# A change to a kernel

A Trainium2 kernel in raw Bass. Each change is traced through the code before it is run; then its result is given, and at the end why.

## The inputs

From the reference program:

~~~python
D_MODEL = 1024
BATCH = 1
SEQ = 512
DEPTH = 1
MEM_LEN = 256
EPS = 1e-6
CONV_WIDTH = 4
SSD_EXPAND = 2
SSD_WIDTH = SSD_EXPAND * D_MODEL
SSD_HEAD_DIM = 64
SSD_HEADS = SSD_WIDTH // SSD_HEAD_DIM
SSD_GROUPS = 4
SSD_STATE = 128
SSD_CHUNK = 128
SSD_CONV_CH = SSD_WIDTH + 2 * SSD_GROUPS * SSD_STATE
LRU_WIDTH = 3 * D_MODEL // 2
LRU_BLOCKS = 16
LRU_BLOCK = LRU_WIDTH // LRU_BLOCKS
LRU_C = 8.0
MEM_HEADS = 4
MEM_HEAD_DIM = D_MODEL // MEM_HEADS
N_BRANCH = 3
SPLIT_POINTS = (
    SSD_WIDTH,
    SSD_WIDTH + SSD_CONV_CH,
    SSD_WIDTH + SSD_CONV_CH + SSD_HEADS,
    SSD_WIDTH + SSD_CONV_CH + SSD_HEADS + LRU_WIDTH,
    SSD_WIDTH + SSD_CONV_CH + SSD_HEADS + 2 * LRU_WIDTH,
    SSD_WIDTH + SSD_CONV_CH + SSD_HEADS + 2 * LRU_WIDTH + D_MODEL,
)
IN_WIDTH = SSD_WIDTH + SSD_CONV_CH + SSD_HEADS + 2 * LRU_WIDTH + D_MODEL + N_BRANCH * D_MODEL
_first_inputs = first_inputs
_narrow_inputs = first_inputs
CHUNK = 64
NEG = -1e30
FOX_HEAD_DIM = 64
def setup_inputs(seed=0):
    out = dict(first_inputs(seed))
    for name, value in second_inputs(seed + 1).items():
        if name != "x":
            out[name + "_2"] = value
    return out
def setup_inputs(seed=0):
    import zlib
    import numpy as np
    out = dict(_drawn_inputs(seed))
    spreads = {}
    factors = {'mem_2': 8.0,
     'g_norm_2': 8.0,
     'g_mem_norm_2': 8.0,
     'g_final_2': 24.03,
     'b_forget_2': 200.0,
     'b_merge_2': 42.122,
     'w_mem_kv_2': 8.0,
     'lam_re_2': 64.0,
     'lam_im_2': 64.0,
     'log_step_2': 64.0,
     's5_b_re_2': 64.0,
     's5_b_im_2': 64.0,
     's5_c_re_2': 64.0,
     's5_c_im_2': 64.0,
     's5_d_2': 4.412,
     'w_glu_2': 8.0,
     'b_glu_2': 200.0,
     'w_proj_fox_2': 3.396,
     'w_proj_s5_2': 4.0,
     'w_proj_mem_2': 8.0}
    for name, (base, spread) in spreads.items():
        noise = np.random.default_rng([zlib.crc32(name.encode()), seed]).standard_normal(out[name].shape)
        drawn = base * np.exp(spread * noise) if base else spread * noise
        out[name] = __import__('jax').numpy.asarray(drawn.astype(out[name].dtype))
    for name, factor in factors.items():
        out[name] = (out[name] * factor).astype(out[name].dtype)
    return out
~~~

## The kernel

This version passes the check below. Parts that the changes do not touch are left out, as marked.

~~~python
import concourse.bass as bass
from concourse import mybir
from contextlib import ExitStack
P = 128
SEQ, MEM, DM = 512, 256, 1024
KT = DM // P
CH, NCH = 128, SEQ // 128
EPS = 1e-6
SLOTS, RAW = 4, 2
SQRT_2_OVER_PI = 0.7978845608028654
XBC_T, Z_T, LRU_T, MEMKV_T = 24, 16, 12, 16
B_DT = 0
# ... lines 13 to 23 left out
PCOLS = [("norm_g", 8), ("conv_w", 4 * 24), ("conv_b", 24), ("ssd_d", 16), ("ssd_g", 16),
# ... lines 25 to 27 left out
         ("log_step", 24), ("s5_d", 6), ("b_glu", 6), ("b_forget", 1)]
# ... lines 29 to 33 left out
B_FL = B_END1
B_UG = B_FL + 1
B_FOX = B_UG + 12
B_GLU = B_FOX + 24
B_KV2 = B_GLU + 6
B_QG = B_KV2 + 8
B_M2 = B_QG + 8
B_OUT2 = B_M2 + 6 * KT
B_END = B_OUT2 + KT
# ... lines 43 to 48 stand in the diff
    f32, f32r = mybir.dt.float32, mybir.dt.float32r
    ALU, ACT, AX = mybir.AluOpType, mybir.ActivationFunctionType, mybir.AxisListType
    mult, add, sub, vmin, vmax = ALU.mult, ALU.add, ALU.subtract, ALU.min, ALU.max
    ctx = ExitStack()
    with ctx:
        ctx.enter_context(nc.sbuf_tensor("arena", [P, ARENA // 4], f32))
        def at(name, shape, kb, dt=f32):
            size = 4
            for s in shape[1:]:
                size *= s
            assert kb * 1024 + size <= ARENA, (name, kb, size)
            return nc.alloc_sbuf_tensor_at(name, shape, dt, offset=BASE + int(kb * 1024))
        def sem(name):
            return ctx.enter_context(nc.semaphore(name))
        h_hi, h_lo = at("h_hi", [P, KT, SEQ], 0, f32r), at("h_lo", [P, KT, SEQ], 16, f32r)
        raw = at("raw", [P, RAW, KT * P], 32)
        w_hi, w_lo = at("w_hi", [P, SLOTS, KT, P], 40, f32r), at("w_lo", [P, SLOTS, KT, P], 56, f32r)
        pcol = at("pcol", [P, NPC], 72)
        ones = at("ones", [P, P], 74.5)
        ident = at("ident", [P, P], 75)
        tril = at("tril", [P, P], 75.5)
        negm = at("negm", [P, P], 76)
        small = at("small", [P, 512], 76.5)
        tmp = [at(f"tmp{i}", [P, SEQ], 79 + 2 * i) for i in range(6)]
        tmp_r = at("tmp_r", [P, SEQ], 91, f32r)
        REG = 93
# ... lines 75 to 111 left out
        fq, fk = at("fq", [P, 6, SEQ], REG + 24), at("fk", [P, 6, SEQ], REG + 36)
        fv = at("fv", [P, NCH, 6 * P], REG + 48)
        fg = at("fg", [P, 6, SEQ], REG + 60)
# ... lines 115 to 118 left out
        cf = at("cf", [P, 4, 2, 32], REG + 82)
        v_tmp = at("v_tmp", [P, SEQ], REG + 83)
        sc5 = at("sc5", [P, 20, 24], REG + 112)
        sum_f = at("sum_f", [P, SEQ], REG + 98)
# ... lines 123 to 133 stand in the diff
        m2_hi, m2_lo = at("m2_hi", [P, KT, MEM], REG + 56, f32r), at("m2_lo", [P, KT, MEM], REG + 64, f32r)
        yn_hi, yn_lo = at("yn_hi", [P, 4, SEQ], REG + 56, f32r), at("yn_lo", [P, 4, SEQ], REG + 64, f32r)
        gm = at("gm", [P, 4, SEQ], REG + 72)
        q2 = at("q2", [P, 4, SEQ], REG + 80)
# ... lines 138 to 141 left out
        bank = [ctx.enter_context(nc.psum_tensor(f"bank{i}", [P, SEQ], f32)) for i in range(8)]
        acc = bank[0:2]
        p_gate, p_x, p_bc, p_y, p_off, p_st = bank[2], bank[2], bank[3:5], bank[5], bank[6], bank[7]
        p_norm = bank[7]
# ... lines 146 to 149 left out
        consts_ready, hi_ready, lo_ready, block_done, acc_free = (
            sem(n) for n in ("consts_ready", "hi_ready", "lo_ready", "block_done", "acc_free"))
# ... lines 152 to 174 left out
        x2_ready, x2_kept, nu_ready, enu_ready, f_ready = (
            sem(n) for n in ("x2_ready", "x2_kept", "nu_ready", "enu_ready", "f_ready"))
        acc_read, step_ready, t_exp, tables_ready = (
            sem(n) for n in ("acc_read", "step_ready", "t_exp", "tables_ready"))
        s5_loaded, fpt_dve, u_cur_ready, address_step2 = (sem(n) for n in ("s5_loaded", "fpt_dve", "u_cur_ready", "address_step2"))
# ... lines 180 to 184 left out
        fz_ready, fcur_ready, fm_ready, fs_mm, fmx_ready, fe_ready, fn_ready, fp_tr, fpt_ready, fo_mm, fo_ready = (
            sem(n) for n in ("fz_ready", "fcur_ready", "fm_ready", "fs_mm", "fmx_ready", "fe_ready", "fn_ready",
# ... lines 187 to 194 left out
        class Steps:
            def __init__(self, eng, own):
                self.eng, self.own, self.n, self.turn = eng, own, 0, 0
            def __call__(self, ins):
                ins.then_inc(self.own, 1)
                self.n += 1
                self.eng.wait_ge(self.own, self.turn + self.n)
            def loop(self, count, steps, body):
                first = self.n
                with self.eng.Fori(0, count) as i:
                    self.turn = i * steps
                    body(i)
                assert self.n - first == steps, f"{self.own}: {self.n - first} steps in a turn, not {steps}"
                self.turn, self.n = 0, first + count * steps
        def made(eng, ins, what, value):
            ins.then_inc(what, 1)
            eng.wait_ge(what, value)
        def col(name, j=0, rows=P):
            return pcol[0:rows, bass.ds(j + PC[name], 1)]
        def col12(name):
            return pcol[:, PC[name]:PC[name] + 12]
        def score(h, t):
# ... lines 217 to 222 stand in the diff
        @block.sync
        def _(sp):
            sp.dma_start(x_t[:], A["x_t"]).then_inc(x_loaded, 16)
            sp.dma_start(pcol[:], A["pcol"]).then_inc(par_loaded, 16)
            for b in range(RAW):
                sp.dma_start(raw[:, b], A["wstream"][b]).then_inc(raw_ready[b], 16)
            def two_blocks(i):
                for r in range(RAW):
                    sp.wait_ge(lo_ready, i * RAW + (r + 1))
                    sp.dma_start(raw[:, r], A["wstream"][bass.ds(i * RAW + (RAW + r), 1)].rearrange("o p c -> (o p) c")
                                 ).then_inc(raw_ready[r], 16)
            with sp.Fori(0, (B_END - RAW) // RAW) as i:
                two_blocks(i)
            for b in range(B_END - (B_END - RAW) % RAW, B_END):
# ... lines 237 to 240 left out
        def _(pool):
            step = Steps(pool, s_pool)
            step(pool.memset(ones[:], 1.0))
            step(pool.memset(negm[:], 0.0))
            step(pool.affine_select(out=ident[:], in_=ones[:], compare_op=ALU.is_equal, fill=0.0, base=0,
                                    pattern=[[-1, P]], channel_multiplier=1))
            step(pool.affine_select(out=tril[:], in_=ones[:], compare_op=ALU.is_ge, fill=0.0, base=0,
                                    pattern=[[1, P]], channel_multiplier=-1))
            made(pool, pool.affine_select(out=negm[:], in_=negm[:], compare_op=ALU.is_ge, fill=-1e30, base=0,
                                          pattern=[[-1, P]], channel_multiplier=1), consts_ready, 1)
            def lower_parts(first, off, count):
                for b in range(first, first + count):
                    pool.wait_ge(hi_ready, off + (b + 1))
# ... lines 254 to 264 stand in the diff
                    lower_parts(B_FOX + r, j * 4, 1)
                    s, e = j * 4 + r, et[:, r % 2]
                    pool.wait_ge(e_used, s + 1)
                    def u(c):
                        return turn_u[:, bass.ds(s, 1), :, c].rearrange("p o a -> p (o a)").unsqueeze(2).to_broadcast([P, 16, 32])
                    def v(c):
                        return turn_v[:, bass.ds(s, 1), :, c].to_broadcast([P, 16, 32])
                    w = [x.rearrange("p (a b) -> p a b", a=16) for x in (e[:, 0], e[:, 1], pool_t[:])]
                    def product(out, a, b):
                        pool.sem_inc(address_step2, 1)
                        step(pool.tensor_tensor(out, a, b, mult))
                    product(w[0], u(0), v(0))
                    product(w[2], u(1), v(1))
                    step(pool.tensor_tensor(e[:, 0], e[:, 0], pool_t[:], sub))
                    product(w[1], u(0), v(1))
# ... lines 280 to 292 stand in the diff
            def activate(out, *args, **more):
                act.sem_inc(address_step, 1)
                return act.activation(out, *args, **more)
            def upper(b, off):
                act.wait_ge(raw_ready[b % RAW], off * 8 + 16 * (b // RAW + 1))
                made(act, act.activation(w_hi[:, b % SLOTS].rearrange("p k c -> p (k c)"), raw[:, b % RAW], ACT.Copy),
                     hi_ready, off + (b + 1))
            def turn(b, off, more=True):
                act.wait_ge(block_done, off + (b + 1))
                if more:
                    upper(b + SLOTS, off)
# ... lines 304 to 389 left out
            def lru_gates(i):
                for half in range(2):
# ... lines 392 to 398 left out
                    for t in range(3):
                        turn(B_LG + 6 * half + t, i * 12)
                        step(activate(l_r[:, t], bank[2 + (t % 2) * 2][:], ACT.Sigmoid, bias=col("lru_b_a", g * 3 + t)))
                        made(act, activate(l_i[:, t], bank[3 + (t % 2) * 2][:], ACT.Sigmoid,
                                                 bias=col("lru_b_x", g * 3 + t)), sig_ready, g * 3 + (t + 1))
# ... lines 404 to 440 left out
            def exponentials(h):
# ... lines 442 to 444 left out
                for t in range(4):
                    ins = act.activation(probs[h % 2][:, t], score(h, t), ACT.Exp, scale=1.0 / 16, bias=maxima(h, t, what=1),
                                         accum_out=maxima(h, t, what=2))
# ... lines 448 to 456 left out
            def merge_mem(i):
                for r in range(2):
# ... lines 459 to 463 left out
                    made(act, activate(g_hi[:, bass.ds(i * 2 + r, 1)].rearrange("p o t -> p (o t)"),
                                             merged[:, bass.ds(i * 2 + r, 1)].rearrange("p o t -> p (o t)"), ACT.Copy),
                         mg_hi, v)
            step.loop(4, 0, merge_mem)
# ... lines 468 to 471 left out
            step.loop(2, 0, outs)
# ... lines 473 to 476 left out
            made(act, act.activation(tmp[2][:], p_norm[:], ACT.Sqrt, scale=1.0 / DM, bias=EPS), root_ready, 3)
# ... lines 478 to 480 left out
            act.dma_start(x2_keep, x1[:]).then_inc(x2_kept, 16)
            act.wait_ge(sq_summed, 4 * KT)
            made(act, act.activation(tmp[2][:], p_norm[:], ACT.Sqrt, scale=1.0 / DM, bias=EPS), root_ready, 4)
# ... lines 484 to 491 stand in the diff
                return x[:, bass.ds(j, 1)].rearrange("p o t -> p (o t)")
            def read(out, *args, n, **more):
                made(act, activate(out, *args, **more), acc_read, n + 3)
            def u_gs(i):
                for r in range(4):
                    turn(B_UG + r, i * 4)
                    j, n = i * 2 + r // 2, i * 4 + r
                    read(tile(gs if r % 2 else u5, j), acc[r % 2][:], ACT.Silu if r % 2 else ACT.Copy, n=n)
            step.loop(3, 0, u_gs)
            act.dma_start(s5m[:], A["s5m"][0]).then_inc(s5_loaded, 16)
            def fox_s5(j):
                made(act, activate(u_cur[:], tile(u5, j), ACT.Copy), u_cur_ready, j + 1)
                for r in range(4):
                    turn(B_FOX + r, j * 4)
                    n = j * 4 + (12 + r)
                    if r == 0:
                        read(tile(fq, j), acc[0][:], ACT.Copy, n=n, scale=0.125)
                    elif r == 1:
                        read(tile(fk, j), acc[1][:], ACT.Copy, n=n)
                    elif r == 2:
                        read(v_tmp[:], acc[0][:], ACT.Copy, n=n)
                    else:
                        read(tile(fg, j), acc[1][:], ACT.Silu, n=n)
                act.dma_start(s5m[:], A["s5m"][bass.ds(j + 1, 1)].rearrange("o p c -> (o p) c")).then_inc(s5_loaded, 16)
                act.wait_ge(v5_tr, j + 1)
                made(act, activate(fv[:, :, bass.ds(j * P, P)], bank[7][:].rearrange("p (k d) -> p k d", k=NCH), ACT.Copy),
                     v_evac, j + 1)
                act.wait_ge(y5_ready, j * 2 + 1)
                made(act, activate(tmp[0][:], tile(u5, j), ACT.Square), y5_sq, j + 1)
                act.wait_ge(y5_arg, j + 1)
                made(act, act.activation(tmp[1][:], tmp[0][:], ACT.Sigmoid, scale=2 * SQRT_2_OVER_PI), y5_sig, j + 1)
            step.loop(6, 0, fox_s5)
            act.wait_ge(s5_loaded, 16 * 7)
            for j in range(6):
                act.wait_ge(y5_ready, 12)
                made(act, act.activation(y5_hi[:, j], u5[:, j], ACT.Copy), y5h, j + 1)
            for j in range(6):
                turn(B_GLU + j, 0)
# ... lines 530 to 556 stand in the diff
            act.dma_start(mem2[:], A["mem2_t"]).then_inc(mem2_loaded, 16)
            act.wait_ge(mem2_loaded, 16)
            norm(4, lambda k: mem2[:, k], KT, 4 * KT, MEM)
            split(3 * KT, KT, m2_hi)
            for j in range(8):
                turn(B_KV2 + j, 0)
                if j < 4:
                    made(act, act.activation(mk2[:, j], acc[j % 2][:, 0:MEM], ACT.Copy), acc_read, 2 + 42 + j + 1)
                else:
                    made(act, act.activation(tmp[j % 2][:, 0:MEM], acc[j % 2][:, 0:MEM], ACT.Copy), acc_read, 2 + 42 + j + 1)
                    act.wait_ge(v2_tr, j - 3)
                    made(act, act.activation(mv2[:, :, (j - 4) * P:(j - 3) * P],
                                             bank[3 + j % 2][:, 0:MEM].rearrange("p (m d) -> p m d", m=2), ACT.Copy),
                         mv2_ready, j - 3)
            def q_gm(i):
                for r in range(4):
                    turn(B_QG + r, i * 4)
                    j, n = i * 2 + r // 2, i * 4 + (50 + r)
                    read(tile(gm if r % 2 else q2, j), acc[r % 2][:], ACT.Silu if r % 2 else ACT.Copy, n=n)
            step.loop(2, 0, q_gm)
            def exponentials2(h):
# ... lines 578 to 580 left out
                for t in range(4):
                    ins = act.activation(probs2[h % 2][:, t], score(h, t), ACT.Exp, scale=P ** -0.5,
                                         bias=maxima(h, t, what=1), accum_out=maxima(h, t, what=2))
# ... lines 584 to 590 left out
            def merge2(i):
                for r in range(2):
                    for n in range(3):
                        v = i * 6 + (3 * r + n + 1)
                        turn(B_M2 + 6 * r + 2 * n, i * 12)
                        made(act, activate(tmp[2 + (r + n) % 2][:], p_gate[:], ACT.Sigmoid,
                                           bias=col("b_merge", i * 2 + (r + n * KT))), gate2_ready, v)
# ... lines 598 to 613 left out
        def _(dve):
# ... lines 615 to 617 left out
            def tile(x, j):
                return flat(x[:, bass.ds(j, 1)])
            def free_acc(value):
                dve.sem_inc(acc_free, 1)
# ... lines 622 to 634 left out
            def log1p_exp(u, e, out, w, n):
                z, z2, s = w
                step(dve.tensor_scalar(z, e, 2.0, None, add))
                step(dve.reciprocal(z, z))
                step(dve.tensor_tensor(z, z, e, mult))
                step(dve.tensor_tensor(z2, z, z, mult))
                step(dve.tensor_scalar(s, z2, 1.0 / 17, None, mult))
                for m in (15, 13, 11, 9, 7, 5, 3):
                    step(dve.scalar_tensor_tensor(s, s, 1.0 / m, z2, add, mult))
                step(dve.scalar_tensor_tensor(s, s, 1.0, z, add, mult))
                step(dve.tensor_scalar(z2, u, 0.0, None, vmax))
                step(dve.scalar_tensor_tensor(out, s, 2.0, z2, mult, add))
            dve.sem_inc(acc_free, 2)
# ... lines 648 to 650 left out
            dve.wait_ge(block_done, B_DT + 1)
# ... lines 652 to 673 left out
            def xbc(i):
                for r in range(4):
                    j = i * 4 + r
                    dve.wait_ge(block_done, j + (B_XBC + 1))
                    dve.wait_ge(hi_ready, i * 4 + (B_XBC + SLOTS + r))
# ... lines 679 to 688 left out
            def group(g):
                for r in range(4):
# ... lines 691 to 718 left out
                    for c in (1, 2):
                        for e in range(2):
                            hs = slice(64 * e, 64 * e + 64)
# ... lines 722 to 747 left out
            def merge(base, per, gate0, first):
                tiles = 4 if per == 3 else 2
                def body(i):
                    for r in range(tiles):
# ... lines 752 to 754 left out
                        dve.wait_ge(block_done, i * (tiles * per) + (base + per * (r + 1)))
# ... lines 756 to 766 left out
            def lru_x(i):
                for r in range(4):
                    j = i * 4 + r
                    dve.wait_ge(block_done, j + (B_LX + 1))
# ... lines 771 to 810 left out
            def kv(i):
                for r in range(4):
                    j = i * 4 + r
                    dve.wait_ge(block_done, j + (B_KV + 1))
# ... lines 815 to 817 left out
            def values(i):
                for r in range(4):
                    j = i * 4 + r
                    dve.wait_ge(block_done, j + (B_KV + KT + 1))
# ... lines 822 to 900 left out
            def queries(i):
                for r in range(4):
                    j = i * 4 + r
                    dve.wait_ge(block_done, j + (B_Q + 1))
# ... lines 905 to 907 left out
            def largest(h, done, ready, scale):
                dve.wait_ge(done, h + 1)
                for t in (0, 2):
                    two = bank[3 * (1 - h % 2) + t // 2][:].rearrange("p (t m) -> p t m", t=2)
# ... lines 912 to 933 left out
            def merge_mem(i):
                for r in range(2):
                    j, v = i * 2 + r, i * 2 + (r + 1)
                    dve.wait_ge(gate_ready, v + 2 * KT)
                    dve.wait_ge(block_done, i * 4 + (B_MMEM + 2 * r + 2))
                    step(dve.tensor_tensor(tmp[4][:], acc[(M_OF[B_MMEM] + r) % 2][:], tmp[2 + r % 2][:], mult))
# ... lines 940 to 943 left out
            step.loop(4, 2, merge_mem)
            dve.wait_ge(xre_loaded, 16)
            def outs(i):
                for r in range(4):
                    j = i * 4 + r
                    dve.wait_ge(block_done, j + (B_OUT + 1))
                    made(dve, dve.tensor_tensor(tile(x1, j), acc[(M_OF[B_OUT] + r) % 2][:], tile(x1, j), add), x1_ready, j + 1)
                    free_acc(0)
            step.loop(2, 0, outs)
            dve.wait_ge(root_ready, 3)
            step(dve.reciprocal(tmp[3][:], tmp[2][:]))
            for k in range(KT):
                made(dve, dve.scalar_tensor_tensor(x1[:, k], x1[:, k], col("final_g", k), tmp[3][:], mult, mult),
# ... lines 957 to 970 stand in the diff
                cm = s5m[:, 256:512].rearrange("p (s c h) -> p s c h", s=4, c=2)
                f = [sc5[:, c, bass.ds(j * 4, 4)].unsqueeze(2).to_broadcast([P, 4, 32]) for c in (18, 19)]
                w = tmp[0][:, 0:128].rearrange("p (s h) -> p s h", s=4)
# ... lines 974 to 979 left out
                for r in range(4):
                    s = j * 4 + r
                    er, ei = et[:, r % 2, 0], et[:, r % 2, 1]
                    p, q_ = bank[2 + 3 * (r % 2)][:], bank[3 + 3 * (r % 2)][:]
# ... lines 984 to 1002 left out
                    dve.sem_inc(e_used, 1)
                dve.wait_ge(h_free, j * 4 + 5)
                made(dve, dve.scalar_tensor_tensor(tile(u5, j), tile(u5, j), col("s5_d", j), bank[4][:], mult, add),
# ... lines 1006 to 1011 left out
            step.loop(6, 58, fox_s5)
# ... lines 1013 to 1015 left out
            for j in range(6):
                dve.wait_ge(acc_read, 2 + 36 + j + 1)
                t = tmp[j % 2][:]
                step(dve.tensor_tensor(t, u5[:, j], tmp[2 + j % 2][:], mult))
# ... lines 1020 to 1052 stand in the diff
            dve.wait_ge(mem2_loaded, 16)
            norm_split(4, 3 * KT, lambda k: mem2[:, k], "g_mem_norm_2", KT, m2_hi, m2_lo, MEM)
            largest(0, sc2_mm, mx2_ready, P ** -0.5)
            for h in range(4):
# ... lines 1057 to 1059 left out
                for m in range(2):
                    dve.wait_ge(p2_tr, 2 * h + m + 1)
                    made(dve, dve.tensor_copy(probs2_t[:, m], bank[5 + m][:]), p2t_ready, 2 * h + m + 1)
                dve.wait_ge(o2_mm, h + 1)
                made(dve, dve.tensor_tensor(tmp[h % 2][:], bank[7][:], gm[:, h], mult), yn_in, h + 1)
                dve.wait_ge(yn_hi_ready, h + 1)
                made(dve, dve.tensor_tensor(yn_lo[:, h], tmp[h % 2][:], yn_hi[:, h].bitcast(f32), sub), yn_done, h + 1)
            def merge2(i):
                for r in range(2):
                    for n in range(3):
                        v, a = i * 6 + (3 * r + n + 1), acc[(M_OF[B_M2] + 3 * r + n) % 2][:]
                        g = tmp[2 + (r + n) % 2][:]
                        dve.wait_ge(gate2_ready, v)
                        dve.wait_ge(block_done, i * 12 + (B_M2 + 6 * r + 2 * n + 2))
# ... lines 1074 to 1086 left out
            for j in range(8):
                dve.wait_ge(block_done, B_OUT2 + j + 1)
# ... lines 1089 to 1096 left out
        def _(pe):
            step = Steps(pe, s_pe)
            def tile(x, j):
                return x[:, bass.ds(j, 1)].rearrange("p o t -> p (o t)")
            def weights(b, off, out, hi, lo, ks, slots=None, start=True, stop=True):
                pe.wait_ge(lo_ready, off + (b + 1))
                slots = slots or range(len(ks))
                for n, (s, k) in enumerate(zip(slots, ks)):
# ... lines 1105 to 1107 left out
                    last = pe.matmul(out, wlo, hi(k), start=False, stop=stop and n == len(ks) - 1)
# ... lines 1109 to 1123 left out
            weights(B_DT, 0, acc[0][:], *H, range(KT)).then_inc(block_done, 1)
            def simple(base, count):
                m = M_OF[base]
                def body(i):
                    for r in range(4):
                        free(m + r, i * 4)
                        weights(base + r, i * 4, acc[(m + r) % 2][:], *H, range(KT)).then_inc(block_done, 1)
# ... lines 1131 to 1144 left out
            pe.wait_ge(acc_free, M_OF[B_Z] + 2)
            def group(g):
# ... lines 1147 to 1156 left out
                for r in range(4):
# ... lines 1158 to 1162 left out
                    for e in range(2):
                        pe.wait_ge(accm_ready, pair * 2 + (e + 1))
                        pe.matmul(p_bc[e][:], ones[0:32, :], accm[:, e], start=True, stop=True).then_inc(bc_mm, 1)
                    weights(B_Z + r, g * 4, acc[r % 2][:], *H, range(KT)).then_inc(block_done, 1)
# ... lines 1167 to 1181 left out
                for r in range(4):
                    pe.wait_ge(gsq_ready, g * 4 + (r + 1))
                    pe.matmul(p_norm[:], ones[:], tmp[r % 2][:], start=r == 0, stop=r == 3).then_inc(gsum_mm, 1)
# ... lines 1185 to 1189 left out
            def merge(base, gate0, hi, lo, k1, k2):
                per, tiles, m = (3, 4, M_OF[base]) if k2 else (2, 2, M_OF[base])
                def body(i):
                    off = i * (tiles * per)
                    for r in range(tiles):
                        b = base + per * r
                        weights(b, off, p_gate[:], *H, range(KT)).then_inc(block_done, 1)
                        free(m + r, i * tiles)
                        weights(b + 1, off, acc[(m + r) % 2][:], hi, lo, range(k1), stop=not k2).then_inc(block_done, 1)
                        if k2:
                            weights(b + 2, off, acc[(m + r) % 2][:], hi, lo, range(KT, KT + k2), start=False
                                    ).then_inc(block_done, 1)
# ... lines 1202 to 1206 left out
            def lru_gates(i):
                for half in range(2):
                    g = i * 2 + half
                    pe.wait_ge(xls_ready, g * 3 + 3)
                    for t in range(3):
# ... lines 1212 to 1215 left out
                        X = (lambda k: xl_hi[:, k], lambda k: xl_lo[:, k])
                        ks = LRU_KS[t]
                        weights(b, i * 12, pa[:], *X, ks, slots=ks)
                        weights(b, i * 12, px[:], *X, ks, slots=[3 + k for k in ks]).then_inc(block_done, 1)
                    for t in range(3):
                        if t == 2:
                            pe.wait_ge(lsilu_ready, g * 3 + 1)
                        elif t == 0 and not half:
                            pe.wait_ge(acc_free, M_OF[B_LX] + LRU_T + 2)
                        weights(B_LG + 6 * half + 3 + t, i * 12, acc[(half + t) % 2][:], *H, range(KT)).then_inc(block_done, 1)
# ... lines 1226 to 1231 left out
            def keys(i):
                for r in range(4):
                    free(M_OF[B_KV] + r, i * 4)
                    weights(B_KV + r, i * 4, acc[(M_OF[B_KV] + r) % 2][:, 0:MEM], *MM, range(KT)).then_inc(block_done, 1)
            with pe.Fori(0, 2) as i:
                keys(i)
            def values(i):
                for r in range(4):
                    j = i * 4 + r
                    free(M_OF[B_KV] + KT + r, i * 4)
                    weights(B_KV + KT + r, i * 4, acc[(M_OF[B_KV] + r) % 2][:, 0:MEM], *MM, range(KT)
                            ).then_inc(block_done, 1)
# ... lines 1244 to 1275 left out
            def outs(i):
                for r in range(4):
                    m = M_OF[B_OUT] + r
                    free(m, i * 4)
                    weights(B_OUT + r, i * 4, acc[m % 2][:], lambda k: g_hi[:, k], lambda k: g_lo[:, k], range(KT)
                            ).then_inc(block_done, 1)
# ... lines 1282 to 1287 left out
            weights(B_FL, 0, acc[M_OF[B_FL] % 2][:], *H, range(KT)).then_inc(block_done, 1)
            pe.wait_ge(acc_free, M_OF[B_FL] + 3)
            def read(n):
                pe.wait_ge(acc_read, n + 1)
            def u_gs(i):
                for r in range(4):
                    read(i * 4 + r)
                    weights(B_UG + r, i * 4, acc[r % 2][:], *H, range(KT)).then_inc(block_done, 1)
            with pe.Fori(0, 3) as i:
                u_gs(i)
            pe.wait_ge(acc_read, 2 + 12)
# ... lines 1299 to 1304 left out
            def fox_s5(j):
# ... lines 1306 to 1308 left out
                for r in range(4):
                    read(j * 4 + (12 + r))
                    weights(B_FOX + r, j * 4, acc[r % 2][:], *H, range(KT)).then_inc(block_done, 1)
                    if r < 3:
                        inputs(j, r + 1)
                    if r == 3:
                        pe.wait_ge(acc_read, j * 4 + 17)
                        for k in range(NCH):
                            ins = pe.transpose(bank[7][:, k * P:(k + 1) * P], v_tmp[:, k * P:(k + 1) * P], ident[:])
# ... lines 1318 to 1321 left out
                    for c in range(2):
                        ins = pe.matmul(bank[4][32 * r:32 * r + 32, :], cf[:, r, c], tmp[4 + c][:], start=c == 0, stop=c == 1)
                    ins.then_inc(h_free, 1)
                pe.wait_ge(v_evac, j + 1)
            pe.sem_inc(h_free, 1)
            with pe.Fori(0, 6) as j:
                fox_s5(j)
            pe.wait_ge(y5l, 6)
            for j in range(6):
# ... lines 1331 to 1359 stand in the diff
                read(42 + j)
                weights(B_KV2 + j, 0, acc[j % 2][:, 0:MEM], lambda k: m2_hi[:, k], lambda k: m2_lo[:, k], range(KT)
                        ).then_inc(block_done, 1)
                if j >= 4:
                    pe.wait_ge(acc_read, 2 + 42 + j + 1)
                    for m in range(2):
                        ins = pe.transpose(bank[3 + j % 2][:, m * P:(m + 1) * P], tmp[j % 2][:, m * P:(m + 1) * P], ident[:])
                    ins.then_inc(v2_tr, 1)
            def q_gm(i):
                for r in range(4):
                    read(i * 4 + (50 + r))
                    weights(B_QG + r, i * 4, acc[r % 2][:], *H, range(KT)).then_inc(block_done, 1)
            with pe.Fori(0, 2) as i:
                q_gm(i)
            pe.wait_ge(acc_read, 2 + 58)
# ... lines 1375 to 1395 left out
            def merge2(i):
                for r in range(2):
                    for n, (hi, lo, ks) in enumerate(branches):
                        b, m = B_M2 + 6 * r + 2 * n, M_OF[B_M2] + 3 * r + n
                        weights(b, i * 12, p_gate[:], *H, range(KT)).then_inc(block_done, 1)
                        free(m, i * 6)
                        weights(b + 1, i * 12, acc[m % 2][:], hi, lo, range(ks)).then_inc(block_done, 1)
                        pe.wait_ge(gate2_ready, i * 6 + (3 * r + n + 1))
            with pe.Fori(0, 4) as i:
                merge2(i)
            pe.wait_ge(mg2_done, KT)
            for j in range(8):
                m = M_OF[B_OUT2] + j
                free(m)
                weights(B_OUT2 + j, 0, acc[m % 2][:], lambda k: g2_hi[:, k], lambda k: g2_lo[:, k], range(KT)
                        ).then_inc(block_done, 1)
                if j >= 1:
                    sum_square(j - 1, 5 * KT + j)
            sum_square(KT - 1, 6 * KT)
def _stream2(I, np):
# ... lines 1416 to 1422 stand in the diff
        out += [cols(w_in, o + j * P) for o in (o_q, o_k, o_v, o_gf)]
    out += [cols(I["w_glu_2"][0], j * P) for j in range(6)]
    out += [cols(I["w_mem_kv_2"][0], j * P) for j in range(8)]
    for j in range(4):
        out += [cols(w_in, o_qm + j * P), cols(w_in, o_gm + j * P)]
    for j in range(KT):
        for n, w in enumerate(("w_proj_fox_2", "w_proj_s5_2", "w_proj_mem_2")):
# ... lines 1430 to 1439 stand in the diff
        c = s5m[j, :, 256:].reshape(P, 4, 2, 32)
        for g in range(8):
            s, e = g // 2, g % 2
            for n, (b_, c_) in enumerate((("s5_b_re_2", "s5_c_re_2"), ("s5_b_im_2", "s5_c_im_2"))):
                s5m[j, 16 * g:16 * g + 16, n * P + 64 * e:n * P + 64 * e + 64] = I[b_][0, 8 * j + g].T
                c[64 * e:64 * e + 64, s, n, 16 * e:16 * e + 16] = I[c_][0, 8 * j + g].T
    return {"mem2_t": _channels_first(I["mem_2"][0], np), "s5m": s5m}
def _columns(v, np):
    v = np.asarray(v)
    if v.shape[-1] % P:
        padded = np.zeros(v.shape[:-1] + (P,), v.dtype)
        padded[..., :v.shape[-1]] = v
        v = padded
    return np.moveaxis(v.reshape(v.shape[:-1] + (-1, P)), -1, 0)
def _taps(w, np):
    return np.swapaxes(_columns(w, np), 1, 2).reshape(P, -1)
def _block(w, rows, cols, np):
    part = w[rows, cols]
# ... lines 1458 to 1470 left out
def _stream1(I, np):
    w_in = I["w_in"][0]
# ... lines 1473 to 1500 left out
    return np.ascontiguousarray(np.concatenate(t, axis=1))
def kernel(**inputs):
# ... lines 1503 to 1505 left out
    I = {k: np.asarray(v) for k, v in inputs.items()}
# ... lines 1507 to 1520 left out
~~~

## The check

Each version is built for the chip and then run in the instruction-level simulator with its race detector on. The run must end, and the outputs must be finite and agree with the reference within bounds. A version can fail by a data race, a semaphore race, a deadlock, NaN or inf, wrong values, a read of memory that it has not written, or a refusal by the build. The simulator fills memory that was never written with NaN and refuses most reads of bytes that still belong to an earlier tile.

## Change 1, to the kernel above

~~~diff
--- before.py
+++ after.py
@@ -43,6 +43,8 @@
 LRU_KS = ((0, 1), (0, 1, 2), (1, 2))
 M_OF = {B_DT: 0, B_XBC: 1, B_Z: 25, B_MSSD: 25, B_LX: 33, B_KV: 45, B_MLRU: 61, B_Q: 69, B_MMEM: 77, B_OUT: 85,
         B_FL: 93, B_M2: 94, B_OUT2: 118}
+FOX_AT = (7 * P, 8 * P, 4 * P, 0)
+FOX_T_AT = (0, 4 * P, 8 * P, 7 * P)
 BASE, ARENA = 16512, 212800
 MAGIC = 12582912.0
 def build(nc, A, out):
@@ -123,11 +125,11 @@
         pool_t = at("pool_t", [P, SEQ], REG + 85)
         u_cur = at("u_cur", [P, SEQ], REG + 87)
         y5_hi, y5_lo = at("y5_hi", [P, 6, SEQ], REG + 72, f32r), at("y5_lo", [P, 6, SEQ], REG + 84, f32r)
-        fq_cur = [at(f"fq_cur{e}", [P, SEQ], REG + 72 + 2 * e) for e in range(2)]
-        fv_cur = at("fv_cur", [P, NCH, P], REG + 76)
-        f_p = [at(f"f_p{t}", [P, SEQ], REG + 78 + 2 * t) for t in range(4)]
-        f_pt = [at(f"f_pt{t}", [P, SEQ], REG + 86 + 2 * t) for t in range(4)]
-        fm = at("fm", [P, SEQ], REG + 94)
+        fq_cur = [[at(f"fq_cur{b}{e}", [P, SEQ], REG + 72 + 4 * b + 2 * e) for e in range(2)] for b in range(2)]
+        fk_cur = [[at(f"fk_cur{b}{e}", [P, SEQ], REG + 80 + 4 * b + 2 * e) for e in range(2)] for b in range(2)]
+        fv_cur = [at(f"fv_cur{b}", [P, NCH, P], REG + 88 + 2 * b) for b in range(2)]
+        f_p = [at(f"f_p{e}", [P, 1280], REG + 92 + 8 * e) for e in range(2)]
+        f_pt = at("f_pt", [P, 1280], REG + 105)
         f_hi, f_lo = at("f_hi", [P, 6, SEQ], REG + 24, f32r), at("f_lo", [P, 6, SEQ], REG + 36, f32r)
         mem2 = at("mem2", [P, KT, MEM], REG + 48)
         mk2, mv2 = at("mk2", [P, 4, MEM], REG + 48), at("mv2", [P, 2, SEQ], REG + 52)
@@ -217,6 +219,10 @@
             return bank[3 * (1 - h % 2) + t // 2][:, (t % 2) * MEM:(t % 2 + 1) * MEM]
         def maxima(h, t, n=1, what=0):
             return scol(96 + 16 * (h % 2) + 4 * what + t, n)
+        def fbank(e, n):
+            return bank[2 + 3 * e + n]
+        def fcol(e, t, what, n=1):
+            return scol(300 + 16 * e + 4 * what + t, n)
         def scol(j, n=1, rows=P):
             return small[0:rows, j:j + n]
         block = ctx.enter_context(nc.Block())
@@ -254,11 +260,15 @@
                     made(pool, pool.tensor_tensor(w_lo[:, b % SLOTS].rearrange("p k c -> p (k c)"), raw[:, b % RAW],
                                                   w_hi[:, b % SLOTS].rearrange("p k c -> p (k c)").bitcast(f32), sub),
                          lo_ready, off + (b + 1))
-            lower_parts(0, 0, SLOTS)
-            with pool.Fori(1, B_FOX // SLOTS) as i:
-                lower_parts(0, i * SLOTS, SLOTS)
-            for b in range(B_FOX // SLOTS * SLOTS, B_FOX):
-                lower_parts(b, 0, 1)
+            def blocks(first, end):
+                up = -(-first // SLOTS) * SLOTS
+                for b in range(first, up):
+                    lower_parts(b, 0, 1)
+                with pool.Fori(up // SLOTS, end // SLOTS) as i:
+                    lower_parts(0, i * SLOTS, SLOTS)
+                for b in range(end // SLOTS * SLOTS, end):
+                    lower_parts(b, 0, 1)
+            blocks(0, B_FOX)
             pool.wait_ge(tables_ready, 1)
             def powers(j):
                 for r in range(4):
@@ -280,13 +290,29 @@
                     product(w[2], u(1), v(0))
                     made(pool, pool.tensor_tensor(e[:, 1], e[:, 1], pool_t[:], add), e_made, s + 1)
             step.loop(6, 20, powers)
-            first = B_FOX + 24
-            for b in range(first, -(-first // SLOTS) * SLOTS):
-                lower_parts(b, 0, 1)
-            with pool.Fori(-(-first // SLOTS), B_END // SLOTS) as i:
-                lower_parts(0, i * SLOTS, SLOTS)
-            for b in range(B_END // SLOTS * SLOTS, B_END):
-                lower_parts(b, 0, 1)
+            blocks(B_FOX + 24, B_KV2 + SLOTS)
+            pool.wait_ge(acc_read, 2 + 42)
+            pool.wait_ge(f_ready, 1)
+            for b in range(2):
+                for e in range(2):
+                    other = slice(64 - 64 * e, 128 - 64 * e)
+                    made(pool, pool.tensor_copy(fk_cur[b][e][other], sum_f[other]), fz_ready, 2 * b + e + 1)
+            def pairs(i):
+                for b in range(2):
+                    j = i * 2 + b
+                    pool.wait_ge(fo_mm, j * 2 + 2)
+                    def copy(out, x, n):
+                        pool.sem_inc(address_step2, 1)
+                        made(pool, pool.tensor_copy(out, x), fcur_ready, j * 7 + n)
+                    for e in range(2):
+                        own, other = slice(64 * e, 64 * e + 64), slice(64 - 64 * e, 128 - 64 * e)
+                        copy(fq_cur[b][e][own], fq[own, bass.ds(j, 1)].rearrange("p o t -> p (o t)"), 3 * e + 1)
+                        copy(fk_cur[b][e][own], fk[own, bass.ds(j, 1)].rearrange("p o t -> p (o t)"), 3 * e + 2)
+                        copy(fq_cur[b][e][other], ident[other, bass.ds(j * 2 + (64 * (1 - e) + e), 1)].to_broadcast([64, SEQ]), 3 * e + 3)
+                    copy(fv_cur[b][:], fv[:, :, bass.ds(j * P, P)], 7)
+            with pool.Fori(0, 3) as i:
+                pairs(i)
+            blocks(B_KV2 + SLOTS, B_END)
         @block.scalar
         def _(act):
             step = Steps(act, s_act)
@@ -484,8 +510,8 @@
             split(2 * KT, KT, h_hi)
             turn(B_FL, 0)
             act.wait_ge(nu_ready, 1)
-            step(act.activation(tmp[1][0:12], tmp[0][0:12], ACT.Abs))
-            made(act, act.activation(tmp[1][0:12], tmp[1][0:12], ACT.Exp, scale=-1.0), enu_ready, 1)
+            step(act.activation(tmp[1][:], tmp[0][:], ACT.Abs))
+            made(act, act.activation(tmp[1][:], tmp[1][:], ACT.Exp, scale=-1.0), enu_ready, 1)
             act.wait_ge(x2_kept, 16)
             act.sem_inc(acc_read, 2)
             def tile(x, j):
@@ -530,27 +556,28 @@
                 made(act, act.activation(tmp[2 + j % 2][:], acc[j % 2][:], ACT.Sigmoid, bias=col("b_glu", j)), acc_read, 2 + 36 + j + 1)
                 act.wait_ge(s5_in, j + 1)
                 made(act, act.activation(s_hi[:, j], tmp[j % 2][:], ACT.Copy), s5_hi, j + 1)
-            act.wait_ge(fz_ready, 1)
-            def fox(j):
-                for e in range(2):
-                    hs = slice(64 * e, 64 * e + 64)
-                    step(activate(fq_cur[e][hs], fq[hs, bass.ds(j, 1)].rearrange("p o t -> p (o t)"), ACT.Copy))
-                made(act, activate(fv_cur[:], fv[:, :, bass.ds(j * P, P)], ACT.Copy), fcur_ready, j + 1)
-                for e in range(2):
-                    h = j * 2 + e
-                    for t in range(4):
-                        w = (t + 1) * P
-                        act.wait_ge(fmx_ready, h * 4 + (t + 1))
-                        made(act, act.activation(f_p[t][:, 0:w], bank[2 + t][:, 0:w], ACT.Exp, bias=scol(304 + t),
-                                                 accum_out=scol(308 + t)), fe_ready, h * 4 + (t + 1))
-                    for k in range(2):
-                        act.wait_ge(fp_tr, h * 4 + (2 * k + 1))
-                        kk = 2 * k
-                        made(act, act.activation(f_pt[kk][:, kk * P:], bank[2 + kk][:, kk * P:], ACT.Copy), fpt_ready,
-                             h * 2 + (k + 1))
-                act.wait_ge(fo_mm, j * 2 + 2)
-            step.loop(6, 2, fox)
-            act.wait_ge(fo_ready, 6)
+            def fox_turned(h, e):
+                act.wait_ge(fp_tr, h * 3 + 1)
+                step(act.activation(f_pt[:, 0:SEQ], fbank(e, 0)[:], ACT.Copy))
+                act.wait_ge(fp_tr, h * 3 + 3)
+                made(act, act.activation(f_pt[:, 2 * SEQ:], fbank(e, 2)[:, 0:2 * P], ACT.Copy), fpt_ready, h + 1)
+            def fox_exp(h, e):
+                act.wait_ge(fmx_ready, h + 1)
+                for t in range(4):
+                    o, w = FOX_AT[t], (t + 1) * P
+                    ins = act.activation(f_p[e][:, o:o + w], fbank(e, o // SEQ)[:, o % SEQ:o % SEQ + w], ACT.Exp,
+                                         bias=fcol(e, t, 1), accum_out=fcol(e, t, 2))
+                    made(act, ins, fe_ready, h * 4 + (t + 1))
+            def fox(i, first=False):
+                for n in range(4):
+                    h = i * 4 + n
+                    if not (first and n == 0):
+                        fox_turned(h - 1, (n + 1) % 2)
+                    fox_exp(h, n % 2)
+            fox(0, True)
+            step.loop(2, 4, lambda i: fox(i + 1))
+            fox_turned(11, 1)
+            act.wait_ge(fo_ready, 2 + 6)
             for j in range(6):
                 made(act, act.activation(f_hi[:, j], fg[:, j], ACT.Copy), fh, j + 1)
             act.wait_ge(fl_done, 6)
@@ -957,14 +984,13 @@
                      x2_ready, k + 1)
             norm_split(3, 2 * KT, lambda k: x1[:, k], "g_norm_2", KT, h_hi, h_lo, SEQ)
             dve.wait_ge(block_done, B_FL + 1)
-            step(dve.tensor_scalar(tmp[0][0:12], acc[M_OF[B_FL] % 2][0:12, :], col("b_forget", 0, 12), -1.0, add, mult))
+            step(dve.tensor_scalar(tmp[0][:], acc[M_OF[B_FL] % 2][:], col("b_forget"), -1.0, add, mult))
             free_acc(0)
             dve.sem_inc(nu_ready, 1)
             dve.wait_ge(enu_ready, 1)
-            log1p_exp(tmp[0][0:12], tmp[1][0:12], tmp[5][0:12], (tmp[2][0:12], tmp[3][0:12], tmp[4][0:12]), SEQ)
-            step(dve.memset(tmp[0][0:12], 1.0))
-            step(dve.memset(sum_f[:], 0.0))
-            made(dve, dve.tensor_tensor_scan(sum_f[0:12, :], tmp[0][0:12], tmp[5][0:12], 0.0, mult, add), f_ready, 1)
+            log1p_exp(tmp[0][:], tmp[1][:], tmp[5][:], (tmp[2][:], tmp[3][:], tmp[4][:]), SEQ)
+            step(dve.memset(tmp[0][:], 1.0))
+            made(dve, dve.tensor_tensor_scan(sum_f[:], tmp[0][:], tmp[5][:], 0.0, mult, add), f_ready, 1)
             dve.sem_inc(e_used, 2)
             def fox_s5(j):
                 dve.wait_ge(s5_loaded, j * 16 + 16)
@@ -1020,33 +1046,43 @@
                 made(dve, dve.tensor_tensor(t, t, gs[:, j], mult), s5_in, j + 1)
                 dve.wait_ge(s5_hi, j + 1)
                 made(dve, dve.tensor_tensor(s_lo[:, j], t, s_hi[:, j].bitcast(f32), sub), s5_done, j + 1)
-            dve.wait_ge(block_done, B_GLU + 6)
-            step(dve.memset(fq_cur[0][:], 0.0))
-            made(dve, dve.memset(fq_cur[1][:], 0.0), fz_ready, 1)
-            def fox(j):
-                for e in range(2):
-                    h = j * 2 + e
-                    made(dve, dve.tensor_scalar(fm[:], sum_f[:], ident[:, bass.ds(h, 1)], None, mult), fm_ready, h + 1)
-                    for t in range(4):
-                        w = (t + 1) * P
-                        dve.wait_ge(fs_mm, h * 4 + (t + 1))
-                        step(dve.tensor_tensor(bank[2 + t][:, t * P:w], bank[2 + t][:, t * P:w], negm[:], add))
-                        step(dve.tensor_reduce(scol(300 + t), bank[2 + t][:, 0:w], AX.X, vmax))
-                        made(dve, dve.tensor_scalar(scol(304 + t), scol(300 + t), -1.0, None, mult), fmx_ready,
-                             h * 4 + (t + 1))
-                    for t in range(4):
-                        w = (t + 1) * P
-                        dve.wait_ge(fe_ready, h * 4 + (t + 1))
-                        step(dve.reciprocal(scol(312 + t), scol(308 + t)))
-                        made(dve, dve.tensor_scalar(f_p[t][:, 0:w], f_p[t][:, 0:w], scol(312 + t), None, mult), fn_ready,
-                             h * 4 + (t + 1))
-                    for k in (1, 3):
-                        dve.wait_ge(fp_tr, h * 4 + (k + 1))
-                        step(dve.tensor_copy(f_pt[k][:, k * P:], bank[2 + k][:, k * P:]))
-                    dve.sem_inc(fpt_dve, 1)
-                dve.wait_ge(fo_mm, j * 2 + 2)
-                made(dve, dve.tensor_tensor(tile(fg, j), bank[6][:], tile(fg, j), mult), fo_ready, j + 1)
-            step.loop(6, 28, fox)
+            def fox_max(h, e):
+                dve.wait_ge(fs_mm, h + 1)
+                two = fbank(e, 1)[:, 2 * P:].rearrange("p (t s) -> p t s", t=2)
+                for x, m in ((fbank(e, 0)[:, 3 * P:], negm[:]), (two, negm[:].unsqueeze(1).to_broadcast([P, 2, P])),
+                             (fbank(e, 2)[:, P:2 * P], negm[:])):
+                    step(dve.tensor_tensor(x, x, m, add))
+                for t in range(4):
+                    o, w = FOX_AT[t], (t + 1) * P
+                    step(dve.tensor_reduce(fcol(e, t, 0), fbank(e, o // SEQ)[:, o % SEQ:o % SEQ + w], AX.X, vmax))
+                made(dve, dve.tensor_scalar(fcol(e, 0, 1, 4), fcol(e, 0, 0, 4), -1.0, None, mult), fmx_ready, h + 1)
+            def fox_turned(h, e):
+                dve.wait_ge(fp_tr, h * 3 + 2)
+                made(dve, dve.tensor_copy(f_pt[:, SEQ:2 * SEQ], fbank(e, 1)[:]), fpt_dve, h + 1)
+            def fox_quotients(h, e):
+                dve.wait_ge(fe_ready, h * 4 + 4)
+                step(dve.reciprocal(fcol(e, 0, 3, 4), fcol(e, 0, 2, 4)))
+                for t in range(4):
+                    o, w = FOX_AT[t], (t + 1) * P
+                    ins = dve.tensor_scalar(f_p[e][:, o:o + w], f_p[e][:, o:o + w], fcol(e, t, 3), None, mult)
+                    made(dve, ins, fn_ready, h * 4 + (t + 1))
+            def fox_out(j, b):
+                dve.wait_ge(fo_mm, j * 2 + 6)
+                made(dve, dve.tensor_tensor(tile(fg, j), acc[b][:], tile(fg, j), mult), fo_ready, j + 3)
+            def fox(i, first=False):
+                for n in range(4):
+                    h = i * 4 + n
+                    fox_max(h, n % 2)
+                    if not (first and n == 0):
+                        fox_turned(h - 1, (n + 1) % 2)
+                    fox_quotients(h, n % 2)
+                    if n == 2 or (n == 0 and not first):
+                        fox_out(i * 2 + (n // 2 - 1), 1 - n // 2)
+            dve.sem_inc(fo_ready, 2)
+            fox(0, True)
+            step.loop(2, 32, lambda i: fox(i + 1))
+            fox_turned(11, 1)
+            fox_out(5, 1)
             for j in range(6):
                 dve.wait_ge(fh, j + 1)
                 made(dve, dve.tensor_tensor(f_lo[:, j], fg[:, j], f_hi[:, j].bitcast(f32), sub), fl_done, j + 1)
@@ -1331,29 +1367,44 @@
                 read(36 + j)
                 weights(B_GLU + j, 0, acc[j % 2][:], lambda k: y5_hi[:, k], lambda k: y5_lo[:, k], range(6)
                         ).then_inc(block_done, 1)
-            def fox(j):
-                pe.wait_ge(fcur_ready, j + 1)
-                for e in range(2):
-                    h = j * 2 + e
-                    pe.wait_ge(fm_ready, h + 1)
-                    for t in range(4):
-                        w = (t + 1) * P
-                        pe.matmul(bank[2 + t][:, 0:w], fq_cur[e][:, t * P:w],
-                                  fk[:, bass.ds(j, 1), 0:w].rearrange("p o t -> p (o t)"), start=True, stop=False)
-                        pe.matmul(bank[2 + t][:, 0:w], ones[:], fm[:, 0:w], start=False, stop=True).then_inc(fs_mm, 1)
-                    for k in range(4):
-                        pe.wait_ge(fn_ready, h * 4 + 4)
+            def fox_scores(h, j, b, e):
+                pe.wait_ge(fcur_ready, j * 7 + 7)
+                for t in range(4):
+                    o, w = FOX_AT[t], (t + 1) * P
+                    ins = pe.matmul(fbank(e, o // SEQ)[:, o % SEQ:o % SEQ + w], fq_cur[b][e][:, t * P:w],
+                                    fk_cur[b][e][:, 0:w], start=True, stop=True)
+                ins.then_inc(fs_mm, 1)
+            def fox_values(h, j, b, e):
+                pe.wait_ge(fn_ready, h * 4 + 4)
+                for ks in ((0,), (1, 3), (2,)):
+                    for k in ks:
                         for t in range(k, 4):
-                            ins = pe.transpose(bank[2 + k][:, t * P:(t + 1) * P], f_p[t][:, k * P:(k + 1) * P], ident[:])
-                        ins.then_inc(fp_tr, 1)
-                    pe.wait_ge(fpt_ready, h * 2 + 2)
-                    pe.wait_ge(fpt_dve, h + 1)
-                    for k in range(4):
-                        ins = pe.matmul(bank[6][64 * e:64 * e + 64, k * P:], fv_cur[:, k, 64 * e:64 * e + 64],
-                                        f_pt[k][:, k * P:], start=k == 0, stop=k == 3)
-                    ins.then_inc(fo_mm, 1)
-            with pe.Fori(0, 6) as j:
-                fox(j)
+                            o = FOX_T_AT[k] + (t - k) * P
+                            x = FOX_AT[t] + k * P
+                            ins = pe.transpose(fbank(e, o // SEQ)[:, o % SEQ:o % SEQ + P], f_p[e][:, x:x + P], ident[:])
+                    ins.then_inc(fp_tr, 1)
+                if e == 0:
+                    pe.wait_ge(fo_ready, j + 1)
+                pe.wait_ge(fpt_ready, h + 1)
+                pe.wait_ge(fpt_dve, h + 1)
+                for k in range(4):
+                    o = FOX_T_AT[k]
+                    ins = pe.matmul(acc[b][64 * e:64 * e + 64, k * P:], fv_cur[b][:, k, 64 * e:64 * e + 64],
+                                    f_pt[:, o:o + SEQ - k * P], start=k == 0, stop=k == 3)
+                ins.then_inc(fo_mm, 1)
+            def fox(i, last=False):
+                for n in range(4):
+                    h, j, b, e = i * 4 + n, i * 2 + n // 2, n // 2, n % 2
+                    fox_values(h, j, b, e)
+                    if not (last and b):
+                        fox_scores(h + 2, j + 1, 1 - b, e)
+            pe.sem_inc(fo_mm, 4)
+            pe.wait_ge(fz_ready, 4)
+            for e in range(2):
+                fox_scores(e, 0, 0, e)
+            with pe.Fori(0, 2) as i:
+                fox(i)
+            fox(2, True)
             sum_squares(4 * KT, KT, MEM)
             pe.wait_ge(split_lo, 4 * KT)
             for j in range(8):
@@ -1416,7 +1467,9 @@
     w_in = I["w_in_2"][0]
     o_q, o_k, o_v, o_f, o_gf, o_u, o_gs, o_qm, o_gm, o_gl = 0, 768, 1536, 2304, 2316, 3084, 3852, 4620, 5132, 5644
     cols = lambda w, c, n=P: _block(w, slice(0, DM), slice(c, c + n), np)
-    out = [cols(w_in, o_f, 12)]
+    halves = np.zeros((DM, P), w_in.dtype)
+    halves[:, 0:12] = halves[:, 64:76] = w_in[:, o_f:o_f + 12]
+    out = [cols(halves, 0)]
     for j in range(6):
         out += [cols(w_in, o_u + j * P), cols(w_in, o_gs + j * P)]
     for j in range(6):
@@ -1430,10 +1483,12 @@
             out += [cols(w_in, o_gl + n * DM + j * P), cols(I[w][0], j * P)]
     return out + [cols(I["w_out_2"][0], j * P) for j in range(KT)]
 def _params2(I, np):
+    b_forget = np.zeros(P, np.float32)
+    b_forget[0:12] = b_forget[64:76] = I["b_forget_2"][0]
     return [_columns(I["g_norm_2"][0], np), _columns(I["g_mem_norm_2"][0], np), _columns(I["g_final_2"], np),
             _columns(I["b_merge_2"][0], np), _columns(I["lam_re_2"][0].reshape(-1), np),
             _columns(I["lam_im_2"][0].reshape(-1), np), _columns(np.repeat(I["log_step_2"][0], 64), np),
-            _columns(I["s5_d_2"][0], np), _columns(I["b_glu_2"][0], np), _columns(I["b_forget_2"][0], np)]
+            _columns(I["s5_d_2"][0], np), _columns(I["b_glu_2"][0], np), _columns(b_forget, np)]
 def _arrays2(I, np):
     s5m = np.zeros((7, P, 512), np.float32)
     for j in range(6):
~~~

### Trace

1. The diff in order.
 - `FOX_AT`, `FOX_T_AT`: column offsets for packed causal tiles.
 - Buffers: `fq_cur`, `fk_cur`, `fv_cur` doubled at REG+72..92; `f_p[e]` at REG+92 and REG+100; `f_pt` at REG+105; `fm` gone.
 - Helpers `fbank(e, n)` (banks 2-4, 5-7) and `fcol` (`small` columns from 300).
 - Pool: `blocks()` replaces the lower-part loops; seeds `fk_cur` (`fz_ready`); copies pairs (`fcur_ready`, 7 each).
 - ACT and DVE: forget gate on all 128 partitions; new `fox` pipeline, one head ahead.
 - PE: `fox_scores`, `fox_values`; output goes to `acc[b]`.
 - Host: forget weights and bias repeated at columns 0-11 and 64-75.

2. Do the packed tiles fit banks? Scores: t=3 at 0..512 (first bank), t=2 at 512..896 and t=0 at 896..1024 (second), t=1 at 1024..1280 (third). Transposed: k=0 at 0..512, k=1 at 512..896, k=3 at 896..1024, k=2 at 1024..1280. None crosses a bank. The diagonals masked in `fox_max` are first bank 3P.., second bank 2P..3P and 3P.., third bank P..2P, which are t=3, t=2, t=0, t=1. Each score matmul is a single start/stop, so a later start in the second bank clears only bits, not data, as the Trainium skill's PSUM page states.

3. Addresses. `f_p[0]` spans 92..97, `sum_f` stays at 98..100, `f_p[1]` is 100..105, `f_pt` 105..110, `sc5` begins at 112. `fq_cur` is 72..80, `fk_cur` 80..88, `fv_cur` 88..92. No printed live buffer is hit. The homes of `s_hi`, `s_lo` and others in left-out lines cannot be checked against 100..110.

4. Are old contents of 72..96 (`y5_hi`, `y5_lo`) still being read? Pool's first writes follow `pool.wait_ge(acc_read, 2 + 42)`. ACT's GLU read j=5 raises `acc_read` to 2+36+6=44, after the last GLU matmul. `f_p` writes come later through `fcur_ready`, `fs_mm`, `fmx_ready`.

5. Can Pool stop on weights before that? `blocks(B_FOX + 24, B_KV2 + SLOTS)` needs `hi_ready` through block B_KV2+3. `turn(B_GLU + 5, 0)` uppers B_GLU+9 = B_KV2+3, since B_KV2=B_GLU+6. Every needed upper belongs to the GLU turns or to the last trip of `fox_s5` before them, and GLU lower parts come earlier in Pool's order. The remaining 68 blocks follow the copies; ACT makes their uppers only after fox. `blocks` covers each range once: head to a multiple of 4, loop, tail.

6. Does the bias folding compute the same? For e=0, own rows 0..63 hold q and k; rows 64..127 of fk hold `sum_f`, and of fq hold identity column 2j+64, selecting row 64+h. For e=1, rows 0..63 select column 2j+1 = h. The host places heads 0-11 at both row sets. Padding rows have zero weight and bias, giving ln 2 sums of about 355 at most, finite times zero. `sum_f`, `tmp` and `b_forget` are all written on 128 rows, so no unwritten byte enters. The full-width scan replaces the memset.

7. Pair counters. `copy` numbers per pair are 1,2,3,4,5,6,7, and j*7+7 is PE's wait. Pool waits `fo_mm` 2j+2: j=0 wants 2, j=1 wants 4, met by `pe.sem_inc(fo_mm, 4)`; j=2 wants 6, reached when both heads of pair 0 have finished. That frees buffer 0 exactly. PE issues its first increment before waiting `fz_ready`, so no cycle.

8. First heads. PE scores 0 and 1. DVE max(0), ACT exp(0), DVE quotients(0) give `fn_ready` 4. PE transposes head 0; ACT `fox_turned(0)` waits 1 and 3; DVE does max(1), then turned(0) at `fp_tr` 2. max(1) needs `fs_mm` 2, already issued. PE value matmuls see `fo_ready` 2≥1, `fpt_ready` 1, `fpt_dve` 1. Scores(2) need `fcur_ready` 14, allowed by `fo_mm` 4. Then max(2), turned(1), quotients(2), out(0) waits `fo_mm` 6, met by values(1), which needs nothing from out(0).

9. Middle trip, i=1, h=4. Scores(4) are issued after values(2) and need pair 2, whose Pool wait 6 came from head 1. DVE max(4), turned(3) at `fp_tr` 11, quotients(4), out(1) at `fo_mm` 8. values(4) wants `fo_ready` 3, set by out(0). Closed by those lines.

10. Last trip. values(8) wants `fo_ready` 5 (out(2), at h=6); values(10) wants 6 (out(3), at h=8). Scores 10 and 11 follow values 8 and 9; `not (last and b)` omits the rest. DVE turned(11), out(5) waits 16 = 4+12, and `fo_ready` reaches 8, ACT's `2 + 6`.

11. Could single `f_pt` be overwritten while PE reads it? ACT's first write for head h waits `fp_tr` 3h+1, from a transpose issued after head h-1's value matmuls. The Trainium skill's TensorE page says matmuls start and complete in program order. DVE's wait 3h+2 is later still.

12. Bank conflicts. ACT copies the first bank while PE transposes into the second; DVE takes the second only after both k=1 and k=3. Scores h+2 overwrite a trio after `fpt_ready` and `fpt_dve` h+1. Transposes overwrite scores after `fn_ready` 4h+4, which follows every exp. `acc[b]` refill waits `fo_ready` j+1, i.e. out(j-2). Later KV2 matmuls wait `split_lo`, behind `fo_ready` 8.

13. Statistics: `fcol` tops at 331 of 512; its next write for the same e follows `fs_mm` h+3, after `fn_ready` of head h.

14. Step counts: DVE per head 3+4 in max and 1 in quotients, 8×4=32, matching `step.loop(2, 32, ...)`. ACT one step per `fox_turned`, 4. `first` iterations lie outside the loops.

15. Operand legality: Pool touches SBUF only, at partitions 0 or 64; DVE mask adds have one PSUM input; matmul outputs start at 0 or 64. Register expressions such as `h - 1` rest on builder behaviour not printed.

16. No failure was found. The riskiest new access is the shared `f_pt`, closed by `act.wait_ge(fp_tr, h * 3 + 1)` with PE order; the residue is the unseen tenants of REG+100..110. The forecast is a pass.

Verdict before the run: it passes the check (chance of passing: 82 in 100).

### Result

The version passed the check.

## Why change 1 passed

A near version failed with a data race:

~~~text
RaceCondition: Serialization hazard (Pool instruction with Q7 core 0 reading SBUF partitions 64-79 then Pool instruction with Q7 core 4 reading SBUF partitions 64-79): the earlier instruction is Pool instruction #429 and engine Pool is only synchronized with Pool instructions through #420 when the current instruction issues; two Q7 cores both reading, or both writing, the same 16 SBUF partitions at the same time can corrupt data and hang the Pool engine (seen on trn2 hardware). Make the Pool engine wait for the earlier instruction's completion before it issues the current one.
Earlier instruction:
[cut]
~~~

From that version to this one:

~~~diff
--- before.py
+++ after.py
@@ -297,18 +297,18 @@
                 for e in range(2):
                     other = slice(64 - 64 * e, 128 - 64 * e)
-                    pool.tensor_copy(fk_cur[b][e][other], sum_f[other]).then_inc(fz_ready, 1)
+                    made(pool, pool.tensor_copy(fk_cur[b][e][other], sum_f[other]), fz_ready, 2 * b + e + 1)
             def pairs(i):
                 for b in range(2):
                     j = i * 2 + b
                     pool.wait_ge(fo_mm, j * 2 + 2)
-                    def copy(out, x):
+                    def copy(out, x, n):
                         pool.sem_inc(address_step2, 1)
-                        pool.tensor_copy(out, x).then_inc(fcur_ready, 1)
+                        made(pool, pool.tensor_copy(out, x), fcur_ready, j * 7 + n)
                     for e in range(2):
                         own, other = slice(64 * e, 64 * e + 64), slice(64 - 64 * e, 128 - 64 * e)
-                        copy(fq_cur[b][e][own], fq[own, bass.ds(j, 1)].rearrange("p o t -> p (o t)"))
-                        copy(fk_cur[b][e][own], fk[own, bass.ds(j, 1)].rearrange("p o t -> p (o t)"))
-                        copy(fq_cur[b][e][other], ident[other, bass.ds(j * 2 + (64 * (1 - e) + e), 1)].to_broadcast([64, SEQ]))
-                    copy(fv_cur[b][:], fv[:, :, bass.ds(j * P, P)])
+                        copy(fq_cur[b][e][own], fq[own, bass.ds(j, 1)].rearrange("p o t -> p (o t)"), 3 * e + 1)
+                        copy(fk_cur[b][e][own], fk[own, bass.ds(j, 1)].rearrange("p o t -> p (o t)"), 3 * e + 2)
+                        copy(fq_cur[b][e][other], ident[other, bass.ds(j * 2 + (64 * (1 - e) + e), 1)].to_broadcast([64, SEQ]), 3 * e + 3)
+                    copy(fv_cur[b][:], fv[:, :, bass.ds(j * P, P)], 7)
             with pool.Fori(0, 3) as i:
                 pairs(i)
~~~

The easiest place to break was the order between Pool's own copies. The Trainium skill's GPSIMD page states that consecutive Pool instructions are no barrier between Q7 cores. The copies differ in start partition: `own` for e=1 and `other` for e=0 start at 64, while `copy(fv_cur[b][:], ...)` starts at 0 and spans 128. Cores are counted from the operand's start, so partitions 64-79 belong to core 0 in the first kind and to core 4 in the second.

The near version issued these with a bare `.then_inc(fcur_ready, 1)`. Its message names core 0 and then core 4, both reading 64-79. Of the copies in that hunk only the `fv` copy gives core 4 that range, so the pair is likely a start-64 copy followed by it. The message does not name the lines.

The deciding rule, that two cores may not both read the same 16 partitions at once, comes from the message. Here `made(pool, pool.tensor_copy(out, x), fcur_ready, j * 7 + n)` makes Pool wait for each copy before the next issues. The values are 1 to 7 for j=0 and 8 to 14 for j=1. The seeds wait in the same way with `2 * b + e + 1`, 1 to 4. PE's waits alone would not have ordered Pool against itself.

The trace in hindsight. The forecast was right, but no step closed the risk that the near version shows. Step 7 recounted the `copy` numbers and PE's `j*7+7` correctly without noting that `made` also makes Pool wait. Step 15 said "Pool touches SBUF only, at partitions 0 or 64", which holds the needed fact, yet it tested only legality. Recounted: 68 remaining blocks, 32 DVE steps in a turn, `fcol` top 331, `f_pt` at 105 to 110, `fo_ready` 8. The pass settles, for the simulator, step 3's unseen tenants of REG+100 to REG+110 and step 15's register expressions such as `h - 1`. Both rested on left-out lines or unprinted builder behaviour. Nothing was run on a chip.

To carry over. When a change adds a run of Pool copies whose operands start at different partitions, map the Q7 cores from each operand's start and check that Pool waits for each copy's completion before it issues one in which another core takes the same 16 partitions.
